# A change to a kernel

A Trainium2 kernel in raw Bass. Each change is traced through the code before it is run; then its result is given, and at the end why.

## The inputs

From the reference program:

~~~python
D_MODEL = 1024
BATCH = 1
SEQ = 256
DEPTH = 2
N_EVEN = (DEPTH + 1) // 2
N_ODD = DEPTH // 2
CHUNK = 128
SGU_WIDTH = 2 * D_MODEL
SGU_GROUPS = 8
SGU_GROUP_DIM = SGU_WIDTH // SGU_GROUPS
RET_HEADS = 4
RET_DK = D_MODEL // RET_HEADS
RET_DV = 2 * RET_DK
RET_QK = RET_HEADS * RET_DK
RET_V = RET_HEADS * RET_DV
RET_IN = 2 * RET_QK + 2 * RET_V
ROPE_BASE = 10000.0
FFN_DIM = ((8 * D_MODEL // 3 + 127) // 128) * 128
N_EXPERTS = 8
TOP_K = 2
EPS = 1e-6
kernel_name = "hybrid_sgu_retention_moe_adaln"
_drawn_inputs = setup_inputs
def setup_inputs(seed: int = 0) -> dict:
    key = jax.random.key(seed)
    ks = jax.random.split(key, 24)
    def nrm(k, shape, std):
        return jax.random.normal(k, shape, jnp.float32) * std
    D = D_MODEL
    x = nrm(ks[0], (BATCH, SEQ, D), 1.0)
    c = nrm(ks[1], (BATCH, D), 1.0)
    offs = jax.random.randint(ks[2], (BATCH, 1), 0, 1024, dtype=jnp.int32)
    positions = jnp.arange(SEQ, dtype=jnp.int32)[None, :] + offs
    return {
        "x": x,
        "c": c,
        "positions": positions,
        "ada_w": nrm(ks[3], (DEPTH, D, 6 * D), 0.5 * D ** -0.5),
        "ada_b": nrm(ks[4], (DEPTH, 6 * D), 0.02),
        "mix_norm_g": 1.0 + nrm(ks[5], (DEPTH, D), 0.02),
        "ffn_norm_g": 1.0 + nrm(ks[6], (DEPTH, D), 0.02),
        "sgu_w_in": nrm(ks[7], (N_EVEN, D, 2 * SGU_WIDTH), D ** -0.5),
        "sgu_ln_g": 1.0 + nrm(ks[8], (N_EVEN, SGU_WIDTH), 0.02),
        "sgu_ln_b": nrm(ks[9], (N_EVEN, SGU_WIDTH), 0.02),
        "sgu_w_s": nrm(ks[10], (N_EVEN, SGU_GROUPS, CHUNK, CHUNK), 0.5 * CHUNK ** -0.5),
        "sgu_b_s": 1.0 + nrm(ks[11], (N_EVEN, SGU_GROUPS, CHUNK), 0.1),
        "sgu_w_out": nrm(ks[12], (N_EVEN, SGU_WIDTH, D), SGU_WIDTH ** -0.5),
        "ffn_w_gate_up": nrm(ks[13], (N_EVEN, D, 2 * FFN_DIM), D ** -0.5),
        "ffn_w_down": nrm(ks[14], (N_EVEN, FFN_DIM, D), FFN_DIM ** -0.5),
        "ret_w_in": nrm(ks[15], (N_ODD, D, RET_IN), D ** -0.5),
        "ret_w_out": nrm(ks[16], (N_ODD, RET_V, D), RET_V ** -0.5),
        "moe_w_router": nrm(ks[17], (N_ODD, D, N_EXPERTS), D ** -0.5),
        "moe_b_router": nrm(ks[18], (N_ODD, N_EXPERTS), 0.01),
        "moe_w_gate_up": nrm(ks[19], (N_ODD, N_EXPERTS, D, 2 * FFN_DIM), D ** -0.5),
        "moe_w_down": nrm(ks[20], (N_ODD, N_EXPERTS, FFN_DIM, D), FFN_DIM ** -0.5),
        "final_norm_g": 1.0 + nrm(ks[21], (D,), 0.02),
    }
def setup_inputs(seed=0):
    import zlib
    import numpy as np
    out = dict(_drawn_inputs(seed))
    spreads = {}
    factors = {'mix_norm_g': 4.195,
     'ffn_norm_g': 3.996,
     'sgu_ln_g': 8.0,
     'sgu_ln_b': 8.0,
     'moe_b_router': 5.045,
     'final_norm_g': 2.743}
    for name, (base, spread) in spreads.items():
        noise = np.random.default_rng([zlib.crc32(name.encode()), seed]).standard_normal(out[name].shape)
        drawn = base * np.exp(spread * noise) if base else spread * noise
        out[name] = __import__('jax').numpy.asarray(drawn.astype(out[name].dtype))
    for name, factor in factors.items():
        out[name] = (out[name] * factor).astype(out[name].dtype)
    return out
~~~

## The kernel

This version passes the check below. Parts that the changes do not touch are left out, as marked.

~~~python
import concourse.bass as bass
from concourse import mybir
from contextlib import ExitStack
import numpy as np
P = 128
D_MODEL = 1024
SEQ = 256
NCH = SEQ // P
KT = D_MODEL // P
SGU = 2 * D_MODEL
HEADS, DK, DV = 4, 256, 512
RET_IN = 2 * HEADS * DK + 2 * HEADS * DV
FFN = ((8 * D_MODEL // 3 + 127) // 128) * 128
NE = 8
EPS = 1e-6
UNIT = 2048
STEPS = FFN // 256
FU = 3 * STEPS
DENSE_RING, MOE_RING, SPLIT_RING = 9, 11, 3
# ... lines 20 to 29 left out
W_SGU_IN = 0
W_SGU_OUT = W_SGU_IN + 16
W_FFN = W_SGU_OUT + 8
W_RET_IN = W_FFN + FU
W_RET_OUT = W_RET_IN + 24
W_MOE = W_RET_OUT + 8
def dense_stream():
    out, a, w = [], 0, 0
    def ada(n):
        nonlocal a
        for _ in range(n):
            out.append(("A", a // 2, a % 2))
            a += 1
    def split(n):
        nonlocal w
        for _ in range(n):
            out.append(("W", w))
            w += 1
# ... lines 48 to 56 left out
        ada(int((k, s) in FFN_ADA))
    split(2)
    for b in range(1, 12):
        split(1)
        ada(int(b == 1))
        split(1)
        ada(1)
    for j in range(8):
        split(1)
        ada(int(j < 4))
    return out
# ... lines 68 to 73 stand in the diff
ADA_BANK = 3
def trunk(nc, t, out):
    f32, f32r, i32, u32 = mybir.dt.float32, mybir.dt.float32r, mybir.dt.int32, mybir.dt.uint32
    ALU, ACT, AX = mybir.AluOpType, mybir.ActivationFunctionType, mybir.AxisListType
    ctx = ExitStack()
    with ctx:
        base = nc.sbuf_base if not callable(nc.sbuf_base) else nc.sbuf_base()
        base = (base + 63) // 64 * 64
        def at(name, shape, dt, off):
            return nc.alloc_sbuf_tensor_at(name, [P, *shape], dt, offset=base + off)
        def sem(name):
            return ctx.enter_context(nc.semaphore(name))
        KB = 1024
# ... lines 87 to 89 left out
        E0 = RAW0 + 9 * 8 * KB
        raw = [at(f"raw{i}", [UNIT], f32, RAW0 + 8 * KB * i) for i in range(MOE_RING)]
        hi = [at(f"hi{i}", [UNIT], f32r, HI0 + 8 * KB * i) for i in range(SPLIT_RING)]
        lo = [at(f"lo{i}", [UNIT], f32r, LO0 + 8 * KB * i) for i in range(SPLIT_RING)]
        x_sb = at("x_sb", [NCH, D_MODEL], f32, X0)
        h_hi = at("h_hi", [KT, SEQ], f32r, HTH0)
        h_lo = at("h_lo", [KT, SEQ], f32r, HTL0)
        a_hi = at("a_hi", [2, 2, SEQ], f32r, ATH0)
        a_lo = at("a_lo", [2, 2, SEQ], f32r, ATL0)
# ... lines 99 to 104 stand in the diff
        sc_t = at("sc_t", [384], f32, E0 + 14 * KB)
        rope_tmp = at("rope_tmp", [2, P], f32, E0 + 14 * KB)
        xn = at("xn", [NCH, D_MODEL], f32, BIG0)
        u_sb = at("u_sb", [NCH, SGU], f32, BIG0)
        v_sb = at("v_sb", [NCH, SGU], f32, BIG0 + 16 * KB)
        bs_rows = at("bs_rows", [P], f32, BIG0 + 12 * KB)
        ws_raw = at("ws_raw", [8, P], f32, BIG0 + 8 * KB)
# ... lines 112 to 119 left out
        mact = at("mact", [2, 1, 256], f32, BIG0 + 22 * KB)
        gval = at("gval", [KT, P], f32, BIG0 + 24 * KB)
# ... lines 122 to 139 left out
        ident, ones, iota, utri = (cst[:, i, :] for i in range(4))
        vecs = little("vecs", [40])
        sc = little("sc", [KT])
        mods = little("mods", [2, 4, KT])
        mulv = little("mulv", [KT])
# ... lines 145 to 168 left out
        assert base + small[0] <= nc.sbuf_usable_end, (base, small[0], nc.sbuf_usable_end)
        bank = [ctx.enter_context(nc.psum_tensor(f"bank{i}", [P, 512], f32)) for i in range(8)]
        raw_full = [sem(f"raw_full{i}") for i in range(MOE_RING)]
# ... lines 172 to 179 stand in the diff
        sc_ready, var_ready, root_ready = sem("sc_ready"), sem("var_ready"), sem("root_ready")
        ws_masked, ws_tr, ws_ready = sem("ws_masked"), sem("ws_tr"), sem("ws_ready")
        x_ready, ss_ready, xn_ready, tr_ready, val_ready, h_hi_ready, h_ready = (
            sem(n) for n in ("x_ready", "ss_ready", "xn_ready", "tr_ready", "val_ready", "h_hi_ready", "h_ready"))
        gelu_done, v_norm, v_ready, fv_done, y_blk = (
            sem(n) for n in ("gelu_done", "v_norm", "v_ready", "fv_done", "y_blk"))
        t_done, at_hi, at_ready, silu_done, act_ready = (
            sem(n) for n in ("t_done", "at_hi", "at_ready", "silu_done", "act_ready"))
        ang_ready, trig_ready, rope_done, qk_tr, qk_ready, ret_act, scores_done, sct_ready, o_done, o_ss, onorm_done, og_done = (
            sem(n) for n in ("ang_ready", "trig_ready", "rope_done", "qk_tr", "qk_ready", "ret_act", "scores_done",
                             "sct_ready", "o_done", "o_ss", "onorm_done", "og_done"))
        router_done, top_ready, exp_done, sel_ready, pos_done, slots_ready = (
            sem(n) for n in ("router_done", "top_ready", "exp_done", "sel_ready", "pos_done", "slots_ready"))
        pick_ready, pick_tr, pick_t_ready, gathered, gval_ready, g_hi_ready, g_ready, y_out, y_split, scattered, yacc_done = (
            sem(n) for n in ("pick_ready", "pick_tr", "pick_t_ready", "gathered", "gval_ready", "g_hi_ready",
                             "g_ready", "y_out", "y_split", "scattered", "yacc_done"))
        dve_seq, fin_ready, yacc_zero, v_scaled = (
            sem(n) for n in ("dve_seq", "fin_ready", "yacc_zero", "v_scaled"))
        T_DENSE = 8 + STEPS + 8
        T_SGU, T_FFN, T_RET = 0, 8, 8 + STEPS
# ... lines 200 to 203 left out
        def _(sp):
# ... lines 205 to 209 left out
            def rows(w, j):
                return w[256 * j:256 * j + 256, :].rearrange("(k p) n -> p k n", p=P)
            def ffn_load(dst, gate_up, down, kind, s, full):
                if kind == "D":
                    sp.dma_start(dst[:].rearrange("p (k n) -> p k n", k=2), rows(down, s)).then_inc(full, 16)
# ... lines 215 to 217 left out
                sp.dma_start(dst[:].rearrange("p (k n) -> p k n", k=8),
                             src[:, 8 * half:8 * half + 8, 256 * s:256 * s + 256]).then_inc(full, 16)
            for k in range(4):
                g = t[("mix_norm_g", "ffn_norm_g")[k % 2]][k // 2]
                sp.dma_start(vecs[:, 8 * k:8 * k + 8], g.rearrange("(p k) -> p k", p=P)).then_inc(s_vec, 16)
            sp.dma_start(vecs[:, 32:40], t["c"].rearrange("a (p k) -> p (a k)", p=P)).then_inc(s_vec, 16)
# ... lines 224 to 230 stand in the diff
                    if half == 0:
                        if k < 2:
                            sp.wait_ge(acc0_zero, 1)
                        else:
                            sp.wait_ge(acc0_used, k - 1)
                        layer, b = divmod(k, 12)
                        sp.dma_start(acc0[0:1, k % 2, :], t["ada_b"][layer:layer + 1, 512 * b:512 * b + 512]) \
                            .then_inc(acc0_full[k % 2], 16)
                    sp.dma_start(slot_n[:].rearrange("p (k n) -> p k n", k=4), ada_source(k, half)).then_inc(full, 16)
                else:
# ... lines 241 to 246 left out
                    elif w < W_FFN:
                        sp.dma_start(slot_n[:].rearrange("p (k n) -> p k n", k=2),
                                     rows(t["sgu_w_out"][0], w - W_SGU_OUT)).then_inc(full, 16)
# ... lines 250 to 256 left out
                    else:
                        sp.dma_start(slot_n[:].rearrange("p (k n) -> p k n", k=2),
                                     rows(t["ret_w_out"][0], w - W_RET_OUT)).then_inc(full, 16)
                if n == 1:
                    sp.dma_start(x_sb[:], t["x"].rearrange("a (c p) n -> p (a c) n", p=P)).then_inc(s_x, 16)
                    sp.dma_start(bs_rows[0:8, :], t["sgu_b_s"][0]).then_inc(s_ws, 16)
# ... lines 263 to 303 left out
        def raw_times(n):
            return 16 * (n // DENSE_RING + 1)
# ... lines 306 to 309 left out
        def _(act):
            copy = ACT.Copy
            roots = [0]
            def take_root(c0, c1):
                act.wait_ge(var_ready, roots[0] + 1)
                nc.scalar.activation(root[:, c0:c1], rstd[:, c0:c1], ACT.Sqrt).then_inc(root_ready, 1)
                roots[0] += 1
            def split(w):
                n = W_AT[w]
                act.wait_ge(raw_full[n % DENSE_RING], raw_times(n))
                if w >= SPLIT_RING:
                    act.wait_ge(units_pe, w - SPLIT_RING + 1)
                nc.scalar.activation(hi[w % SPLIT_RING][:], raw[n % DENSE_RING][:], copy).then_inc(split_hi, 1)
            def moe_split(u, e_units, experts):
                k, w = SLOT_ORDER[u % MOE_RING], W_MOE + u
                act.wait_ge(raw_full[k], moe_raw_times(k, u, experts))
                act.wait_ge(units_pe, e_units + (w - SPLIT_RING + 1))
                nc.scalar.activation(hi[w % SPLIT_RING][:], raw[k][:], copy).then_inc(split_hi, 1)
            def squares(k, c):
                if k == 0:
                    act.wait_ge(s_x, 16)
                else:
                    act.wait_ge(x_ready, 2 * (k - 1) + c + 1)
                nc.scalar.activation(xn[:, c, :], x_sb[:, c, :], ACT.Square, accum_out=ssq[:, c:c + 1]) \
                    .then_inc(ss_ready, 1)
            def norm_hi(k, c):
                for half in range(2):
                    act.wait_ge(val_ready, 4 * k + 2 * c + half + 1)
                    nc.scalar.activation(h_hi[:, 4 * half:4 * half + 4, P * c:P * c + P],
                                         val_t[:, 4 * half:4 * half + 4, P * c:P * c + P], copy).then_inc(h_hi_ready, 1)
# ... lines 340 to 353 left out
            def down_hi(i, psum, free):
                act.wait_ge(t_done, i + 1)
                if free is not None:
                    act.wait_ge(units_pe, free)
                nc.scalar.activation(a_hi[:, (i - T_SGU) % 2, :, :], psum[:].rearrange("p (k n) -> p k n", k=2),
# ... lines 359 to 376 stand in the diff
                split(W_SGU_IN + 2 * b)
                split(W_SGU_IN + 2 * b + 1)
                gating_gelu(b - 1)
                if b == 4:
                    take_root(0, NCH)
# ... lines 382 to 384 left out
            def down_phase(w0, t0, wnext):
                for j in range(1, 8):
                    if j + 1 < 8:
                        split(w0 + j + 1)
                    down_hi(t0 + j, bank[(2, 0)[j % 2]], w0 + j - 1 if j >= 2 else None)
                if wnext is not None:
                    split(wnext)
# ... lines 392 to 394 left out
            def ffn_silu(s, units, a0, tile, chunks, done):
                act.wait_ge(units_pe, units + (ffn_unit("B", s) + 1))
# ... lines 397 to 401 left out
            def ffn_hi(s, units, t0, parity, chunks):
                act.wait_ge(t_done, t0 + (s + 1))
                act.wait_ge(units_pe, units + (ffn_unit("D", s - 2) + 1 if s >= 2 else 0))
                n = P * chunks
                nc.scalar.activation(a_hi[:, parity, :, 0:n], bank[2][:, 0:2 * n].rearrange("p (k n) -> p k n", k=2),
                                     copy).then_inc(at_hi, 1)
# ... lines 408 to 426 left out
            def ret_v(b):
                act.wait_ge(units_pe, W_RET_IN + 2 * b + 2)
                for c in range(NCH):
                    nc.scalar.activation(rv[:, c, 512 * (b - 4):512 * (b - 4) + 512], bank[BLOCK_BANKS[b % 2][c]][:],
                                         copy).then_inc(ret_act, 1)
# ... lines 432 to 455 left out
                if b >= 9:
                    ret_gate(b - 9)
            split(W_RET_OUT)
# ... lines 459 to 485 stand in the diff
                                             copy).then_inc(pick_t_ready, 1)
                    for s2 in range(STEPS):
                        if u == ffn_unit("B", s2) + 2:
                            ffn_silu(s2, units + W_MOE, steps + T_DENSE, mact, 1, None)
                            if s2 >= 1:
                                ffn_hi(s2 - 1, units + W_MOE, steps + T_DENSE, (s2 - 1) % 2, 1)
# ... lines 492 to 508 stand in the diff
            take_root(0, 1)
            act.wait_ge(x_ready, 8)
            nc.scalar.activation(gval[:, :, :], x_sb[:, 1, :].rearrange("p (k n) -> p k n", k=KT), ACT.Square,
                                 accum_out=ssq[:, 1:2]).then_inc(ss_ready, 1)
            take_root(1, 2)
        @block.gpsimd
        def _(pool):
            nc.gpsimd.memset(acc0[:, :, :], 0.0).then_inc(acc0_zero, 1)
# ... lines 517 to 526 left out
            for j in range(4):
                pool.wait_ge(v_norm, 2)
                pool.wait_ge(ln_full[j % 2], 32 * (j // 2 + 1))
                for c in range(NCH):
                    v = v_sb[:, c, 512 * j:512 * j + 512]
                    nc.gpsimd.tensor_tensor(v, v, ln_rows[:, j % 2, 0, :], ALU.mult).then_inc(v_scaled, 1)
# ... lines 533 to 546 left out
        def _(dve):
# ... lines 548 to 564 left out
            def split(w):
                n = W_AT[w]
                dve.wait_ge(split_hi, w + 1)
                if w >= SPLIT_RING:
                    dve.wait_ge(units_pe, w - SPLIT_RING + 1)
                V.tensor_tensor(lo[w % SPLIT_RING][:], raw[n % DENSE_RING][:], hi[w % SPLIT_RING][:].bitcast(f32),
                                ALU.subtract).then_inc(units_dve, 1)
            chain = [None, None]
            def ada(i):
                n = A_AT[i]
                k, half = divmod(i, 2)
                dve.wait_ge(raw_full[n % DENSE_RING], raw_times(n))
                if half == 0:
                    dve.wait_ge(acc0_full[k % 2], 16 * (k // 2 + 1))
                    if k >= 2:
                        dve.wait_ge(acc_summed, k - 1)
                for kk in range(4):
                    for side in range(2):
                        cols = slice(256 * side, 256 * side + 256)
                        a, first = acc[:, k % 2, cols], half == 0 and kk == 0
                        if not first:
                            dve.wait_ge(*chain[side])
                        ins = V.scalar_tensor_tensor(
                            out=a, in0=raw[n % DENSE_RING][:, 512 * kk + 256 * side:512 * kk + 256 * side + 256],
                            scalar=sc[:, 4 * half + kk:4 * half + kk + 1],
                            in1=acc0[:, k % 2, cols] if first else a, op0=ALU.mult, op1=ALU.add)
                        if side == 1 and first:
# ... lines 592 to 599 stand in the diff
                            chain[side] = (dve_seq, seq[0])
            def mod(k):
                dve.wait_ge(acc_summed, k + 1)
                layer, b = divmod(k, 12)
                part, half = divmod(b, 2)
                if part in (2, 5):
                    dst, src = (gate1 if part == 2 else gate2)[:, 512 * half:512 * half + 512], bank[ADA_BANK][:]
                else:
                    i = {0: 0, 1: 1, 3: 2, 4: 3}[part]
                    rows = slice(64 * half, 64 * half + 64)
                    dst, src = mods[rows, layer, i, :], bank[ADA_BANK][rows, 0:KT]
                V.tensor_copy(dst, src).then_inc(mod_ready, 1)
            def normalize(k, c):
                dve.wait_ge(ss_ready, 2 * k + c + 1)
                rsqrt(ssq[:, c:c + 1], c, c + 1, 1.0 / D_MODEL)
                V.tensor_scalar(xn[:, c, :], x_sb[:, c, :], rstd[:, c:c + 1], None, ALU.mult).then_inc(xn_ready, 1)
            def norm_scale(k):
                layer, second = divmod(k, 2)
                dve.wait_ge(mod_ready, 12 * layer + (4 if not second else 10))
# ... lines 619 to 621 left out
            def norm_values(k, c):
                layer, second = divmod(k, 2)
                for half in range(2):
                    j = 2 * c + half
                    dve.wait_ge(tr_ready, 4 * k + j + 1)
                    for q in range(4):
                        kt = 4 * half + q
# ... lines 629 to 632 left out
                if k < 3:
                    for half in range(2):
                        dve.wait_ge(h_hi_ready, 4 * k + 2 * c + half + 1)
                        at4 = (slice(None), slice(4 * half, 4 * half + 4), slice(P * c, P * c + P))
                        V.tensor_tensor(h_lo[at4], val_t[at4], h_hi[at4].bitcast(f32), ALU.subtract).then_inc(h_ready, 1)
            def residual_norm(k, gate, units, w):
# ... lines 639 to 642 left out
                dve.wait_ge(units_pe, units)
# ... lines 644 to 651 left out
            def down_lo(i, psum):
                dve.wait_ge(at_hi, i + 1)
                V.tensor_tensor(a_lo[:, i % 2, :, :], psum[:].rearrange("p (k n) -> p k n", k=2),
                                a_hi[:, i % 2, :, :].bitcast(f32), ALU.subtract).then_inc(at_ready, 1)
            def add_output(gate, c):
                for half in range(2):
                    cols = slice(512 * half, 512 * half + 512)
                    y = out_tmp[:, 2 * c + half, :]
                    link(V.tensor_tensor(y, bank[4 + 2 * c + half][:], gate[:, cols], ALU.mult))
                    last = V.tensor_tensor(x_sb[:, c, cols], x_sb[:, c, cols], y, ALU.add)
                last.then_inc(x_ready, 1)
# ... lines 663 to 677 stand in the diff
            dve.wait_ge(ws_tr, 1)
            V.tensor_copy(bs_t[:], bank[7][:, 0:8])
            V.tensor_copy(ws_t[:, 0:4, :], bank[5][:].rearrange("p (g n) -> p g n", g=4)).then_inc(ws_ready, 1)
# ... lines 681 to 691 left out
            for b in range(1, 8):
# ... lines 693 to 697 left out
                if b - 1 < 4:
                    for c in range(NCH):
                        dve.wait_ge(gelu_done, 2 * (b - 1) + c + 1)
                        ins = V.bn_stats(stats[:, c, b - 1, :], v_sb[:, c, 512 * (b - 1):512 * b])
# ... lines 702 to 760 left out
            for fn in range(2):
                a, turn, dst = trig[:, 1, :, :], rope_tmp[:, :, :], trig[:, fn, :, :]
# ... lines 763 to 839 left out
            for j in range(1, 8):
                if j < 7:
                    split(W_RET_OUT + j + 1)
                if j < 3:
                    ada(45 + j)
                if j == 1:
                    mod(22)
# ... lines 847 to 853 stand in the diff
                link(V.tensor_tensor(logit[:, c, :], bank[c][:, 0:NE], brow[:], ALU.add))
                link(V.max(top[:, c, :], logit[:, c, :]))
                link(V.max_index(topi[:, c, :], top[:, c, :], logit[:, c, :]))
            link(V.tensor_copy(topf[:, :, :], topi[:, :, :]))
            V.tensor_tensor(wts[:, :, 0], top[:, :, 1], top[:, :, 0], ALU.subtract).then_inc(top_ready, 1)
            for c in range(NCH):
                for i in range(2):
                    ins = V.tensor_scalar(oh[:, i, c, :], iota[:, 0:NE], topf[:, c, i:i + 1], None, ALU.is_equal)
            link(ins)
            V.tensor_tensor(m_sel[:, :, :], oh[:, 0, :, :], oh[:, 1, :, :], ALU.add).then_inc(sel_ready, 1)
# ... lines 864 to 881 left out
            def moe_split(u, units):
                k, w = SLOT_ORDER[u % MOE_RING], W_MOE + u
                dve.wait_ge(split_hi, units + (w + 1))
                dve.wait_ge(units_pe, units + (w - SPLIT_RING + 1))
                V.tensor_tensor(lo[w % SPLIT_RING][:], raw[k][:], hi[w % SPLIT_RING][:].bitcast(f32),
                                ALU.subtract).then_inc(units_dve, 1)
            def pick_tokens(e):
                for c in range(NCH):
# ... lines 890 to 904 stand in the diff
                    cols = slice(512 * half, 512 * half + 512)
                    last = V.scalar_tensor_tensor(out=yacc[:, c, cols], in0=bank[b + half][:],
                                                  scalar=gates[:, c, bass.ds(col, 1)], in1=yacc[:, c, cols],
# ... lines 908 to 924 stand in the diff
                    if u == 25:
# ... lines 926 to 932 stand in the diff
                            ffn_act(s2, steps + NCH * STEPS, mact, 1)
                            if s2 >= 1:
                                ffn_lo(s2 - 1, steps + T_DENSE, (s2 - 1) % 2, 1)
# ... lines 936 to 951 stand in the diff
                V.tensor_scalar(slot[:, :, :], slot[:, :, :], float(P), None, ALU.subtract).then_inc(slots_ready, 1)
                dve.wait_ge(slots_ready, 2)
# ... lines 954 to 961 stand in the diff
                V.tensor_tensor(x_sb[:, c, :], x_sb[:, c, :], yacc[:, c, :], ALU.add).then_inc(x_ready, 1)
            dve.wait_ge(s_fing, 16)
            for c in range(NCH):
                dve.wait_ge(ss_ready, 8 + c + 1)
                rsqrt(ssq[:, c:c + 1], c, c + 1, 1.0 / D_MODEL)
                V.scalar_tensor_tensor(out=yacc[:, c, :], in0=x_sb[:, c, :], scalar=rstd[:, c:c + 1], in1=fin_g[:],
                                       op0=ALU.mult, op1=ALU.mult).then_inc(fin_ready, 1)
        @block.tensor
        def _(pe):
            mm, tr = nc.tensor.matmul, nc.tensor.transpose
            def in_part(w, half, b, c):
                wh, wl = hi[w % SPLIT_RING], lo[w % SPLIT_RING]
                for kk in range(4):
                    kt = 4 * half + kk
                    ah, al = h_hi[:, kt, P * c:P * c + P], h_lo[:, kt, P * c:P * c + P]
                    cols = slice(512 * kk, 512 * kk + 512)
# ... lines 978 to 985 left out
            def down_part(w, parity, first, final, c):
                wh, wl = hi[w % SPLIT_RING], lo[w % SPLIT_RING]
                for kk in range(2):
                    ah, al = (a[:, parity, kk, P * c:P * c + P] for a in (a_hi, a_lo))
                    for half in range(2):
                        o = bank[4 + 2 * c + half][:]
                        cols = slice(1024 * kk + 512 * half, 1024 * kk + 512 * half + 512)
# ... lines 993 to 1000 left out
            def last_downs(w, i):
                down_part(w, i % 2, False, False, 0)
                unit_here(w + 1)
                pe.wait_ge(at_ready, i + 2)
                down_part(w + 1, (i + 1) % 2, False, True, 0).then_inc(first_chunk, 1)
# ... lines 1006 to 1013 stand in the diff
                            unit_here(w + half)
# ... lines 1015 to 1020 stand in the diff
                return a[:, c, :].rearrange("p (q k) -> p k q", k=KT)[:, kt, :]
            def norm_transposes(k, c):
                for j in (2 * c, 2 * c + 1):
                    half = j % 2
                    pe.wait_ge(xn_ready, 2 * k + c + 1)
                    for q in range(4):
                        kt = 4 * half + q
                        last = tr(bank[4 + j][:, P * q:P * q + P], tile_of(xn, c, kt), ident)
                    last.then_inc(tr_ready, 1)
            def ada_sum(k):
                pe.wait_ge(units_dve, A_AT[2 * k + 1] + 1)
                if k:
                    pe.wait_ge(mod_ready, k)
                a = acc[:, k % 2, :]
                if (k % 12) // 2 in (2, 5):
                    mm(bank[ADA_BANK][:], ones, a, start=True, stop=True).then_inc(acc_summed, 1)
# ... lines 1037 to 1048 stand in the diff
                for g in range(8):
                    last = tr(bank[5 + g // 4][:, P * (g % 4):P * (g % 4) + P], ws_raw[:, g, :], ident)
                last.then_inc(ws_tr, 1)
# ... lines 1052 to 1084 left out
            def down_phase(w0, t0, src, ready, banks_read, sums):
                for j in range(8):
                    if j % 2 == 0:
                        pe.wait_ge(ready, j // 2 + 1)
                    if j >= 2:
                        pe.wait_ge(at_ready, t0 + j - 1)
                    down_transposes(j, src, (2, 0)[j % 2])
                    if j >= 1:
                        w, i = w0 + j - 1, t0 + j - 1
                        unit_here(w)
                        pe.wait_ge(at_ready, i + 1)
                        if j == 1:
                            pe.wait_ge(banks_read, 4)
                        if j == 7:
                            last_downs(w, i)
                        else:
                            down_unit(w, i % 2, j == 1, False, NCH)
                        if j in sums:
                            ada_sum(sums[j])
            pe.wait_ge(gelu_done, 16)
            down_phase(W_SGU_OUT, T_SGU, u_sb, y_blk, y_blk, {2: 8, 6: 9})
            def ffn_transposes(s, tile, chunks):
                for kk in range(2):
                    for c in range(chunks):
                        n = P * (chunks * kk + c)
                        last = tr(bank[2][:, n:n + P], tile[:, s % 2, c, P * kk:P * kk + P], ident)
                last.then_inc(t_done, 1)
# ... lines 1112 to 1191 left out
            pe.wait_ge(mod_ready, 24)
# ... lines 1193 to 1197 left out
            mm(b3[:, 16:24], ones, m_sel[:, 0, :], start=True, stop=False)
            mm(b3[:, 16:24], ones, m_sel[:, 1, :], start=False, stop=True).then_inc(pos_done, 1)
            pe.wait_ge(slots_ready, 1)
            def gather(n):
                pe.wait_ge(pick_ready, n)
                for kt in range(KT):
# ... lines 1204 to 1210 stand in the diff
                    mm(bank[b + half][:], pick_t[:, c, :], y_hi[:, cols], start=True, stop=False)
# ... lines 1212 to 1228 stand in the diff
                    else:
                        in_unit(w, int(kind == "B"), (s % 2,), 1)
                    if kind == "B" and s:
                        pe.wait_ge(act_ready, steps + (STEPS + s))
                        pe.wait_ge(at_ready, steps + (T_DENSE + s - 1))
                        ffn_transposes(s - 1, mact, 1)
                    if u == 1:
                        pe.wait_ge(y_split, turn + 1)
                        pe.wait_ge(pick_t_ready, one + 1)
                        scatter(0, 6)
                    if u == 3:
                        pe.wait_ge(yacc_done, turn * NCH + 1)
                        scatter(1, 6)
                    if u == 5:
                        for c in range(NCH):
                            last = tr(bank[3][:, P * c:P * c + P], pick[:, c, :], ident)
                        last.then_inc(pick_tr, 1)
                    if u == 27:
                        pe.wait_ge(yacc_done, turn * NCH + 2)
                        gather(turn + 2)
# ... lines 1249 to 1255 stand in the diff
            with pe.Fori(0, NE) as e:
                expert(e * FU, e * STEPS, e, e)
            last_scatter(NE + 1, NE + 1)
# ... lines 1259 to 1292 left out
~~~

## The check

Each version is built for the chip and then run in the instruction-level simulator with its race detector on. The run must end, and the outputs must be finite and agree with the reference within bounds. A version can fail by a data race, a semaphore race, a deadlock, NaN or inf, wrong values, a read of memory that it has not written, or a refusal by the build. The simulator fills memory that was never written with NaN and refuses most reads of bytes that still belong to an earlier tile.

## Change 1, to the kernel above

~~~diff
--- before.py
+++ after.py
@@ -68,6 +68,7 @@
 STREAM = dense_stream()
 N_DENSE = len(STREAM)
 W_AT = {u[1]: n for n, u in enumerate(STREAM) if u[0] == "W"}
+W_AT.update({W_MOE + u: N_DENSE + u for u in range(3)})
 A_AT = {2 * u[1] + u[2]: n for n, u in enumerate(STREAM) if u[0] == "A"}
 SLOT_ORDER = [(N_DENSE + i) % DENSE_RING for i in range(DENSE_RING)] + [9, 10]
 BLOCK_BANKS = [(0, 1), (2, 4)]
@@ -99,6 +100,7 @@
         acc = at("acc", [2, 512], f32, E0)
         acc0 = at("acc0", [2, 512], f32, E0 + 4 * KB)
         gate1 = at("gate1", [D_MODEL], f32, E0 + 8 * KB)
+        rows1 = at("rows1", [2, 512], f32, E0 + 8 * KB)
         ws_t = at("ws_t", [8, P], f32, E0 + 12 * KB)
         trig = at("trig", [2, NCH, P], f32, E0 + 12 * KB)
         squares_o = at("squares_o", [512], f32, E0 + 12 * KB)
@@ -172,8 +174,8 @@
         split_hi, units_dve, units_pe, first_chunk = (
             sem(n) for n in ("split_hi", "units_dve", "units_pe", "first_chunk"))
         acc0_full = [sem(f"acc0_full{i}") for i in range(2)]
-        acc0_zero, acc0_used, acc_summed, mod_ready = (
-            sem(n) for n in ("acc0_zero", "acc0_used", "acc_summed", "mod_ready"))
+        acc0_zero, acc0_used, acc_summed, mod_ready, row_summed, row_copied = (
+            sem(n) for n in ("acc0_zero", "acc0_used", "acc_summed", "mod_ready", "row_summed", "row_copied"))
         s_cst, s_x, s_vec, s_ws, s_pos, s_invf, s_decay, s_wr, s_fing, s_out = (
             sem(n) for n in ("s_cst", "s_x", "s_vec", "s_ws", "s_pos", "s_invf", "s_decay", "s_wr", "s_fing", "s_out"))
         ln_full = [sem(f"ln_full{i}") for i in range(2)]
@@ -224,7 +226,9 @@
             sp.dma_start(cst[:], t["consts"].rearrange("p (k n) -> p k n", k=4)).then_inc(s_cst, 16)
             for n, unit in enumerate(STREAM):
                 slot_n, full = raw[n % DENSE_RING], raw_full[n % DENSE_RING]
-                if n >= DENSE_RING:
+                if DENSE_RING <= n < DENSE_RING + 8:
+                    sp.wait_ge(acc_summed, (n - DENSE_RING) // 2 + 1)
+                elif n >= DENSE_RING:
                     sp.wait_ge(units_dve, n - DENSE_RING + 1)
                 if unit[0] == "A":
                     _, k, half = unit
@@ -359,18 +363,28 @@
                                      copy).then_inc(at_hi, 1)
             act.wait_ge(s_vec, 80)
             nc.scalar.activation(sc[:], vecs[:, 32:40], ACT.Silu).then_inc(sc_ready, 1)
+            def copy_row(k):
+                act.wait_ge(row_summed, k + 1)
+                if k >= 2:
+                    act.wait_ge(acc_summed, k - 1)
+                nc.scalar.activation(rows1[0:1, k % 2, :], bank[k % 3][0:1, :], copy).then_inc(row_copied, 1)
+            copy_row(0)
             act.wait_ge(s_cst, 16)
             root_table()
-            for c in range(NCH):
-                squares(0, c)
-                take_root(c, c + 1)
+            squares(0, 0)
+            take_root(0, 1)
+            copy_row(1)
+            squares(0, 1)
+            take_root(1, 2)
+            copy_row(2)
+            copy_row(3)
             def gating_gelu(b):
                 act.wait_ge(units_pe, W_SGU_IN + 2 * b + 2)
                 for c in range(NCH):
                     dst = (v_sb if b < 4 else u_sb)[:, c, 512 * (b % 4):512 * (b % 4) + 512]
                     nc.scalar.activation(dst, bank[BLOCK_BANKS[b % 2][c]][:], ACT.Gelu_apprx_tanh).then_inc(gelu_done, 1)
+            split(W_SGU_IN)
             norm_hi(0, 0)
-            split(W_SGU_IN)
             split(W_SGU_IN + 1)
             norm_hi(0, 1)
             for b in range(1, 8):
@@ -459,27 +473,31 @@
             ret_gate(3)
             down_hi(T_RET, bank[2], None)
             split(W_RET_OUT + 1)
-            down_phase(W_RET_OUT, T_RET, None)
+            down_phase(W_RET_OUT, T_RET, W_MOE)
             root_table()
-            for c in range(NCH):
-                squares(3, c)
-                take_root(c, c + 1)
+            squares(3, 0)
+            take_root(0, 1)
+            squares(3, 1)
+            take_root(1, 2)
+            split(W_MOE + 1)
+            split(W_MOE + 2)
             nc.scalar.activation(warm[:, 6:7], ones[:, 0:1], ACT.Exp)
             act.wait_ge(top_ready, 1)
             nc.scalar.activation(wts[:, :, 1], wts[:, :, 0], ACT.Exp).then_inc(exp_done, 1)
             nc.scalar.activation(warm[:, 7:8], ones[:, 0:1], ACT.Silu)
             def gathered_hi(n):
-                act.wait_ge(gval_ready, n)
-                nc.scalar.activation(h_hi[:, :, 0:P], gval[:, :, :], copy).then_inc(g_hi_ready, 1)
+                for half in range(2):
+                    kts = slice(4 * half, 4 * half + 4)
+                    act.wait_ge(gval_ready, n * 2 + (half - 1))
+                    nc.scalar.activation(h_hi[:, kts, 0:P], gval[:, kts, :], copy).then_inc(g_hi_ready, 1)
             def take_output(units):
                 act.wait_ge(units_pe, units + W_MOE)
                 for half in range(2):
                     nc.scalar.activation(y_hi[:, 512 * half:512 * half + 512], bank[4 + half][:], copy).then_inc(y_out, 1)
-            def expert(units, experts, steps, one, turn):
+            def expert(units, experts, steps, one, turn, last):
                 for u, kind, s in FFN_ORDER:
-                    moe_split(u, units, experts)
-                    if u == 1:
-                        take_output(units)
+                    if u >= 3:
+                        moe_split(u, units, experts)
                     if u == 7:
                         act.wait_ge(pick_tr, one + 1)
                         nc.scalar.activation(pick_t[:, :, :], bank[3][:, 0:SEQ].rearrange("p (c n) -> p c n", c=NCH),
@@ -492,17 +510,27 @@
                     if u == ffn_unit("B", STEPS - 1) + 2:
                         gathered_hi(turn + 2)
                 ffn_hi(STEPS - 1, units + W_MOE, steps + T_DENSE, (STEPS - 1) % 2, 1)
+                if not last:
+                    moe_split(0, units + FU, experts + 1)
+                    moe_split(1, units + FU, experts + 1)
+                take_output(units + FU)
+                if not last:
+                    moe_split(2, units + FU, experts + 1)
             gathered_hi(1)
-            with act.Fori(0, NE) as e:
-                expert(e * FU, e, e * STEPS, e, e)
-            take_output(NE * FU)
+            take_output(0)
+            with act.Fori(0, NE - 1) as e:
+                expert(e * FU, e, e * STEPS, e, e, False)
+            expert((NE - 1) * FU, NE - 1, (NE - 1) * STEPS, NE - 1, NE - 1, True)
             act.wait_ge(slots_ready, 1)
             n_most = act.value_load(most_i[0:1, 0:1], min_val=0, max_val=SEQ)
             with act.If(n_most > P):
                 gathered_hi(NE + 2)
-                with act.Fori(0, NE) as e:
-                    expert(e * FU + NE * FU, e + NE, e * STEPS + NE * STEPS, e + NE, e + NE + 1)
-                take_output(2 * NE * FU)
+                for u in range(3):
+                    moe_split(u, NE * FU, NE)
+                take_output(NE * FU)
+                with act.Fori(0, NE - 1) as e:
+                    expert(e * FU + NE * FU, e + NE, e * STEPS + NE * STEPS, e + NE, e + NE + 1, False)
+                expert((2 * NE - 1) * FU, 2 * NE - 1, (2 * NE - 1) * STEPS, 2 * NE - 1, 2 * NE, True)
             root_table()
             act.wait_ge(x_ready, 7)
             nc.scalar.activation(fin[:], x_sb[:, 0, :], ACT.Square, accum_out=ssq[:, 0:1]).then_inc(ss_ready, 1)
@@ -592,8 +620,9 @@
                             ins.then_inc(acc0_used, 1)
                             chain[side] = (acc0_used, k + 1)
                         elif side == 1 and kk == 3:
-                            ins.then_inc(units_dve, 1)
-                            chain[side] = (units_dve, n + 1)
+                            both = k < 4
+                            ins.then_inc(units_dve, 2 if both else 1)
+                            chain[side] = (units_dve, n + 2 if both else n + 1)
                         else:
                             seq[0] += 1
                             ins.then_inc(dve_seq, 1)
@@ -663,15 +692,14 @@
             dve.wait_ge(sc_ready, 1)
             for k in range(4):
                 ada(2 * k)
-                ada(2 * k + 1)
                 if k:
                     mod(k - 1)
                     if k < 3:
                         normalize(0, k - 1)
             mod(3)
             norm_scale(0)
+            split(W_SGU_IN)
             norm_values(0, 0)
-            split(W_SGU_IN)
             split(W_SGU_IN + 1)
             norm_values(0, 1)
             ada(8)
@@ -847,7 +875,9 @@
                 if j == 4:
                     mod(23)
                 down_lo(T_RET + j, bank[(2, 0)[j % 2]])
+            split(W_MOE)
             residual_norm(3, gate1, W_MOE, None)
+            split(W_MOE + 1)
             dve.wait_ge(s_wr, 32)
             for c in range(NCH):
                 dve.wait_ge(router_done, c + 1)
@@ -890,15 +920,18 @@
                     last = V.tensor_scalar(pick[:, c, :], iota, slot[:, c, bass.ds(e, 1)], None, ALU.is_equal)
                 last.then_inc(pick_ready, 1)
             def gathered_values(n):
-                dve.wait_ge(gathered, n)
-                for kt in range(KT):
-                    last = V.tensor_scalar(gval[:, kt, :], bank[6 + kt // 4][:, P * (kt % 4):P * (kt % 4) + P],
-                                           mulv[:, kt:kt + 1], mods[:, 1, 2, kt:kt + 1], ALU.mult, ALU.add)
-                last.then_inc(gval_ready, 1)
+                for half in range(2):
+                    dve.wait_ge(gathered, n * 2 + (half - 1))
+                    for kt in range(4 * half, 4 * half + 4):
+                        last = V.tensor_scalar(gval[:, kt, :], bank[6 + half][:, P * (kt % 4):P * (kt % 4) + P],
+                                               mulv[:, kt:kt + 1], mods[:, 1, 2, kt:kt + 1], ALU.mult, ALU.add)
+                    last.then_inc(gval_ready, 1)
             def gathered_lo(n):
-                dve.wait_ge(g_hi_ready, n)
-                V.tensor_tensor(h_lo[:, :, 0:P], gval[:, :, :], h_hi[:, :, 0:P].bitcast(f32),
-                                ALU.subtract).then_inc(g_ready, 1)
+                for half in range(2):
+                    kts = slice(4 * half, 4 * half + 4)
+                    dve.wait_ge(g_hi_ready, n * 2 + (half - 1))
+                    V.tensor_tensor(h_lo[:, kts, 0:P], gval[:, kts, :], h_hi[:, kts, 0:P].bitcast(f32),
+                                    ALU.subtract).then_inc(g_ready, 1)
             def scatter_add(n, c, col, b):
                 dve.wait_ge(scattered, n)
                 for half in range(2):
@@ -908,17 +941,16 @@
                                                   op0=ALU.mult, op1=ALU.add)
                 last.then_inc(yacc_done, 1)
                 dve.wait_ge(yacc_done, n)
-            def output_lo():
+            def output_lo(n):
+                dve.wait_ge(y_out, n * 2)
                 for half in range(2):
                     cols = slice(512 * half, 512 * half + 512)
                     last = V.tensor_tensor(y_lo[:, cols], bank[4 + half][:], y_hi[:, cols].bitcast(f32), ALU.subtract)
                 last.then_inc(y_split, 1)
-            def expert(e, units, steps, one, turn):
+            def expert(e, units, steps, one, turn, final):
                 for u, kind, s in FFN_ORDER:
-                    moe_split(u, units)
-                    if u == 1:
-                        dve.wait_ge(y_out, turn * 2 + 2)
-                        output_lo()
+                    if u >= 3:
+                        moe_split(u, units)
                     if u in (3, 5):
                         c = (u - 3) // 2
                         scatter_add(turn * NCH + (c + 1), c, e, 6)
@@ -926,7 +958,7 @@
                         dve.wait_ge(pick_tr, one + 1)
                         pick_tokens(e + 1)
                     if u == 30:
-                        dve.wait_ge(g_ready, turn + 1)
+                        dve.wait_ge(g_ready, turn * 2 + 2)
                         gathered_values(turn + 2)
                     for s2 in range(STEPS):
                         if u == ffn_unit("B", s2) + 2:
@@ -936,16 +968,23 @@
                     if u == ffn_unit("B", STEPS - 1) + 2:
                         gathered_lo(turn + 2)
                 ffn_lo(STEPS - 1, steps + T_DENSE, (STEPS - 1) % 2, 1)
+                if not final:
+                    moe_split(0, units + FU)
+                    moe_split(1, units + FU)
+                output_lo(turn + 2)
+                if not final:
+                    moe_split(2, units + FU)
             def last_scatter(n):
-                dve.wait_ge(y_out, 2 * (n // NCH + 1))
-                output_lo()
                 scatter_add(n + 1, 0, NE, 6)
                 scatter_add(n + 2, 1, NE, 4)
             pick_tokens(0)
+            split(W_MOE + 2)
             gathered_values(1)
             gathered_lo(1)
-            with dve.Fori(0, NE) as e:
-                expert(e, e * FU, e * STEPS, e, e)
+            output_lo(1)
+            with dve.Fori(0, NE - 1) as e:
+                expert(e, e * FU, e * STEPS, e, e, False)
+            expert(NE - 1, (NE - 1) * FU, (NE - 1) * STEPS, NE - 1, NE - 1, True)
             last_scatter(NCH * NE)
             n_most = dve.value_load(most_i[0:1, 0:1], min_val=0, max_val=SEQ)
             with dve.If(n_most > P):
@@ -954,8 +993,12 @@
                 pick_tokens(0)
                 gathered_values(NE + 2)
                 gathered_lo(NE + 2)
-                with dve.Fori(0, NE) as e:
-                    expert(e, e * FU + NE * FU, e * STEPS + NE * STEPS, e + NE, e + NE + 1)
+                for u in range(3):
+                    moe_split(u, NE * FU)
+                output_lo(NE + 2)
+                with dve.Fori(0, NE - 1) as e:
+                    expert(e, e * FU + NE * FU, e * STEPS + NE * STEPS, e + NE, e + NE + 1, False)
+                expert(NE - 1, (2 * NE - 1) * FU, (2 * NE - 1) * STEPS, 2 * NE - 1, 2 * NE, True)
                 last_scatter(NCH * (2 * NE + 1))
             for c in range(NCH):
                 link(V.tensor_tensor(yacc[:, c, :], yacc[:, c, :], gate2[:], ALU.mult))
@@ -1006,8 +1049,9 @@
                 down_part(w, i % 2, False, False, 1).then_inc(units_pe, 1)
                 down_part(w + 1, (i + 1) % 2, False, True, 1).then_inc(units_pe, 1)
             def first_block(k, w, banks):
+                if k:
+                    norm_transposes(k, 0)
                 for c in range(NCH):
-                    norm_transposes(k, c)
                     pe.wait_ge(h_ready, 4 * k + 2 * c + 2)
                     for half in range(2):
                         if c == 0:
@@ -1015,6 +1059,8 @@
                         last = in_part(w + half, half, banks[c], c)
                         if c == 1:
                             last.then_inc(units_pe, 1)
+                        elif half == 0 and k:
+                            norm_transposes(k, 1)
             def unit_here(w):
                 pe.wait_ge(units_dve, W_AT[w] + 1)
             def tile_of(a, c, kt):
@@ -1037,12 +1083,36 @@
                 else:
                     rows = slice(64 * (k % 2), 64 * (k % 2) + 64)
                     cols = a.rearrange("p (q k) -> p k q", k=KT)
+                    row = rows1[:, k % 2, :].rearrange("p (q k) -> p k q", k=KT)
+                    if k < 4:
+                        pe.wait_ge(row_copied, k + 1)
                     for kt in range(KT):
-                        last = mm(bank[ADA_BANK][rows, kt:kt + 1], cols[:, kt, :], ones[:, 0:1], start=True, stop=True)
+                        o = bank[ADA_BANK][rows, kt:kt + 1]
+                        last = mm(o, cols[:, kt, :], ones[:, 0:1], start=True, stop=k >= 4)
+                        if k < 4:
+                            last = mm(o, row[0:1, kt, :], ones[0:1, 0:1], start=False, stop=True)
                     last.then_inc(acc_summed, 1)
-            pe.wait_ge(s_cst, 16)
+            def row_sum(k):
+                n = A_AT[2 * k + 1]
+                pe.wait_ge(raw_full[n % DENSE_RING], raw_times(n))
+                b = bank[k % 3]
+                if k == 3:
+                    pe.wait_ge(row_copied, 1)
+                for kk in range(4):
+                    last = mm(b[0:1, :], sc[:, 4 + kk:5 + kk], raw[n % DENSE_RING][:, 512 * kk:512 * kk + 512],
+                              start=kk == 0, stop=kk == 3)
+                last.then_inc(row_summed, 1)
+            pe.wait_ge(sc_ready, 1)
             for k in range(4):
-                ada_sum(k)
+                row_sum(k)
+                if k == 0:
+                    pe.wait_ge(s_cst, 16)
+                else:
+                    ada_sum(k - 1)
+                if k == 3:
+                    norm_transposes(0, 0)
+                    norm_transposes(0, 1)
+            ada_sum(3)
             def weights_transposed():
                 pe.wait_ge(ws_masked, 1)
                 tr(bank[7][:, 0:8], bs_rows[0:8, :], ident[0:8, 0:8])
@@ -1204,7 +1274,8 @@
                     for c in range(NCH):
                         last = mm(bank[6 + kt // 4][:, P * (kt % 4):P * (kt % 4) + P], tile_of(xn, c, kt),
                                   pick[:, c, :], start=c == 0, stop=c == NCH - 1)
-                last.then_inc(gathered, 1)
+                    if kt % 4 == 3:
+                        last.then_inc(gathered, 1)
             def scatter(c, b):
                 for half in range(2):
                     cols = slice(512 * half, 512 * half + 512)
@@ -1212,17 +1283,17 @@
                     last = mm(bank[b + half][:], pick_t[:, c, :], y_lo[:, cols], start=False, stop=True)
                 last.then_inc(scattered, 1)
             def expert(units, steps, one, turn):
-                pe.wait_ge(g_ready, turn + 1)
                 for u, kind, s in FFN_ORDER:
                     w = W_MOE + u
+                    if u < 2:
+                        pe.wait_ge(g_ready, turn * 2 + (u + 1))
                     if kind == "A":
                         pe.wait_ge(act_ready, steps + (STEPS + max(0, s - 1)))
                     if kind == "D":
-                        if s == STEPS - 1:
+                        pe.wait_ge(at_ready, steps + (T_DENSE + s + 1))
+                        if s == STEPS - 2:
                             pe.wait_ge(act_ready, steps + (STEPS + STEPS))
-                            pe.wait_ge(at_ready, steps + (T_DENSE + s))
-                            ffn_transposes(s, mact, 1)
-                        pe.wait_ge(at_ready, steps + (T_DENSE + s + 1))
+                            ffn_transposes(s + 1, mact, 1)
                     pe.wait_ge(units_dve, units + (N_DENSE + u + 1))
                     if kind == "D":
                         down_unit(w, s % 2, s == 0, s == STEPS - 1, 1)
@@ -1249,7 +1320,7 @@
             def last_scatter(n, picks):
                 pe.wait_ge(y_split, n)
                 pe.wait_ge(pick_t_ready, picks)
-                pe.wait_ge(gval_ready, n)
+                pe.wait_ge(gval_ready, 2 * n)
                 scatter(0, 6)
                 scatter(1, 4)
             gather(1)
~~~

### Trace

1. The hunks, in order:
 - `W_AT` gains W_MOE..W_MOE+2 at stream places N_DENSE..N_DENSE+2.
 - New `rows1` [2,512] f32 lies at E0+8 KB, gate1's bytes.
 - New semaphores `row_summed` and `row_copied`.
 - SP: for n=9..16 the slot release is `acc_summed` in place of `units_dve`.
 - ACT: `copy_row` (banks 0,1,2 to rows1), root order, split before `norm_hi`, early MoE splits, halved `gathered_hi`, `take_output` moved to the expert's end, last expert peeled.
 - DVE: `units_dve` +2 for k<4, odd ada halves dropped, early splits, halved gather steps, `output_lo(n)` moved.
 - PE: `row_sum`, a two-matmul `ada_sum`, earlier norm transposes, two `gathered` increments, `g_ready` per half, the last transposes moved from D10 to D9.

2. Counting of `units_dve`. DVE runs ada(0),(2),(4),(6); each ends with +2, giving 2,4,6,8. `ada_sum(k)` waits for `A_AT[2k+1]+1` = 2k+2 (the DVE call order needs the eight A units to be places 0..7; the stream lines are left out). The saved chain value n+2 is 2k+2 and agrees. The next half-0 ada starts with `first`, so no stale chain is used. ada(8) again adds 1 in stream order.

3. Are slots 1,3,5,7 released too early? They are read by `row_sum` on PE. For n=10 SP waits for `acc_summed` 1. `ada_sum(0)` raises it after `row_copied` 1, which follows `row_summed` 1, attached to that row's last matmul. The DVE read of slot 0 is covered by the `units_dve` wait in the same `ada_sum`. For n=16 the value is (16-9)//2+1 = 4, covering slot 7. n=17 waits for `units_dve` 9, the unit in slot 8. Every overwrite has an owner that has finished.

4. Start-up as a three-engine cycle.
 - PE: row_sum(0), row_sum(1), ada_sum(0), row_sum(2), ada_sum(1), row_sum(3), ada_sum(2), transposes, ada_sum(3).
 - ACT: copy 0, squares 0, root 0, copy 1, squares 1, root 1, copies 2 and 3.
 - DVE: ada 0, ada 2, mod 0, normalize 0, ada 4, mod 1, normalize 1, ada 6, mod 2, mod 3.

 ada_sum(0) needs only copy 0 and ada 0. Root 0 needs normalize 0, after mod 0, after acc_summed 1: met. ada_sum(1) needs copy 1, after root 0: met. Copy 2 needs root 1, after mod 1, after acc_summed 2: met by ada_sum(1). ada_sum(2) needs copy 2 and mod_ready 2. The transposes need `xn_ready` 1 and 2, given before ada 6. ada_sum(3) needs copy 4 in count and mod_ready 3. No ring of waits forms.

5. Banks and rows1. row_sum(3) returns to bank 0 after `row_copied` 1. copy_row(2) and (3) rewrite rows1 after `acc_summed` 1 and 2, whose sums read those rows. The gate1 alias is first written by mod(4) after acc_summed 5, while the last rows1 read is ada_sum(3), acc_summed 4. Only partition 0 is written, and `row[0:1, kt, :]` reads only partition 0. Bank 3 is rewritten only after `mod_ready` k. The first block's writes to banks 0 and 1 follow `row_copied` 4.

6. Is the new sum right and legal? acc holds half 0 and the bias; `row_sum` contracts `sc[:, 4+kk]` [128,1] with raw [128,512] over kk=0..3 into bank[0:1], one 2 KiB bank. Then per kt one matmul with start, and one with K=1 added. `first_mm` clears only bits, as the Trainium skill's PSUM page states, and each kt column is complete before the next start clears them. A K=1 matmul follows K=128 into one bank. The skill reports collisions for different row tiles within one tiling mode and does not say what a partial-K matmul after a full one does; both begin at row 0 and depend on the same output in issue order. No violation is shown. `sc` is covered by the `sc_ready` wait and `ones` by `s_cst` before the first `ada_sum`.

7. First block. For k=0, transposes write banks 4..7 before `h_ready` is awaited, as those banks' first use in the printed lines. For k>0, `norm_transposes(k,1)` sits after half 0 of chunk 0. It waits for `xn_ready` 2k+2; no unit's `units_pe` is raised until c=1 in either order, so it moves only ahead of a unit wait. Banks 6 and 7 were read by add_output(1) on DVE earlier. That closes.

8. Early MoE splits. Slots are (N_DENSE+u)%9 = SLOT_ORDER[u], and raw_times(N_DENSE+u) counts that slot's loads including the new one. The SP load lines and `moe_raw_times` are left out; the slot agrees. split(W_MOE) waits for units_pe W_MOE-2, given once down unit 5 is done, at j=6 of PE's phase; ACT and DVE reach it after their j=7 down pieces. split(+1) waits for W_MOE-1 and comes after residual_norm on DVE and after the second root on ACT. split(+2) waits for W_MOE. split_hi counts stay in order. Whether hi/lo alias a router buffer cannot be fully seen; the printed layout shows none.

9. Expert loop counts. After the three early splits, each expert does u=3..32 and then the next 0,1,2 with units+33: 33 per trip. Fori(0,7) plus the peeled trip, whose `last`/`final` skips the tail, totals 8×33. In the If, three splits with NE*FU are issued first and the same shape follows. Peeled integers go into `bass.ds`, as pick_tokens(0) and NE already do.

10. `y_out`: take_output(0) gives 2, output_lo(1) waits for 2; trip turn gives 2(turn+2), and output_lo(turn+2) waits for exactly that. y_split is 1+turn at trip start, and PE at u=1 waits for turn+1. After trip 7 it is 9; last_scatter waits for NE+1=9. In the If, output_lo(10) gives 10 and turn=9 waits for 10. Is take_output in the If able to read banks 4/5 during `scatter(1, 4)`? It comes after gathered_hi(NE+2), hence after gval, after PE's gather, which follows the last scatter. y_hi is overwritten only after units_pe of the whole expert, past both scatters on PE. First D of a trip comes after the y_split wait at u=1.

11. Halves of the gather. `gathered`, `gval_ready`, `g_hi_ready` and `g_ready` all reach 2n for round n; half waits are 2n-1 and 2n. PE trip turn uses n=turn+1: 2turn+1 at u=0 (kt 0..3) and 2turn+2 at u=1 (kt 4..7). scatter(0,6) at u=1 comes after the second wait, so banks 6/7 are no longer read. gval's rewrite waits for g_ready 2turn+2. h_hi is overwritten after ffn_silu(10) waited for B10. DVE reads bank 6 while PE fills bank 7, different banks. The `+ (half-1)` of -1 on a register expression is a builder matter with no printed refusal.

12. Transposes at D9. PE waits for at_ready T+10, so bank 2 is free, then act_ready 22. DVE's ffn_act(10) sits at u=B10+2; its moe_split there needs only units three back, hence at most B10-1, and ACT's silu needs B10. With B10 ahead of D9 this is met. The order table is left out; a gather before u=30 and B10+2 inside 33 fit B10=29 and D9=31. The tail splits 0,1 need units FU-3 and FU-2; split 2 needs the whole expert, which needs none of them.

13. No fault follows from the printed lines. The riskiest access is PE's direct read of odd raw slots; `sp.wait_ge(acc_summed, (n - DENSE_RING) // 2 + 1)` behind `row_copied` closes it. Residual doubt lies in omitted layout, the order table and the K=1 accumulate. The forecast is a pass.

Verdict before the run: it passes the check (chance of passing: 80 in 100).

### Result

The version passed the check.

## Why change 1 passed

A near version failed with a data race:

~~~text
PsumBankConflict: PSUM bank conflict (core 0): PE WRITE(bank4) and the earlier Activation READ(bank4) both use PSUM bank 4, partitions 0-31, and nothing orders them: the earlier instruction is Activation instruction #10 and engine PE is only synchronized with Activation instructions through #9.
Prior Instruction I-1124 : ACT Activation wait:S[acc_summed]>=2 out=[dt.float32@rows1_74_set+512:[[1024, 1], [1, 512]]] in=[dt.float32@bank4_set:[[512, 1], [1, 512]], 0, 1, 0] func=ActivationFunctionType.Copy  update:S[row_copied]++1
[cut]
~~~

From that version to this one:

~~~diff
--- before.py
+++ after.py
@@ -368,5 +368,5 @@
                 if k >= 2:
                     act.wait_ge(acc_summed, k - 1)
-                nc.scalar.activation(rows1[0:1, k % 2, :], bank[(0, 1, 2, 4)[k]][0:1, :], copy).then_inc(row_copied, 1)
+                nc.scalar.activation(rows1[0:1, k % 2, :], bank[k % 3][0:1, :], copy).then_inc(row_copied, 1)
             copy_row(0)
             act.wait_ge(s_cst, 16)
@@ -1096,5 +1096,7 @@
                 n = A_AT[2 * k + 1]
                 pe.wait_ge(raw_full[n % DENSE_RING], raw_times(n))
-                b = bank[(0, 1, 2, 4)[k]]
+                b = bank[k % 3]
+                if k == 3:
+                    pe.wait_ge(row_copied, 1)
                 for kk in range(4):
                     last = mm(b[0:1, :], sc[:, 4 + kk:5 + kk], raw[n % DENSE_RING][:, 512 * kk:512 * kk + 512],
~~~

The weak place is the bank that `row_sum(3)` fills and `copy_row(3)` reads. On PE, `norm_transposes(0, 0)` comes after `row_sum(3)` and `ada_sum(2)` but before `ada_sum(3)`. Only `ada_sum(3)` waits for `row_copied` 4, so the transposes, which write `bank[4 + j]` for banks 4 to 7, start knowing only the third copy.

The near version gave k=3 bank 4. Its message names an Activation copy from `bank4` waiting `acc_summed` at 2; that is `copy_row(3)`, whose wait is `k - 1`. The PE write is not named, but after `row_sum(3)` and before the wait in `ada_sum(3)` only `norm_transposes(0, 0)` writes bank 4. "only synchronized ... through #9" fits `ada_sum(2)`, which waits for `row_copied` 3.

Here `bank[k % 3]` moves the row to bank 0, which `norm_transposes` does not touch. Bank 0 is next written by the first block, behind `ada_sum(3)`. Its earlier reader, `copy_row(0)`, is covered by `pe.wait_ge(row_copied, 1)`; `ada_sum(0)`, issued before `row_sum(3)`, already waits for the same value, so the change of bank is the deciding line.

The rule is in the message and on the Trainium skill's PSUM page: two engines on one bank and quadrant must be ordered. What the chip does with the near version was not run.

The trace in hindsight. The forecast was right. Step 5 decided it: row 3 returns to bank 0 "after `row_copied` 1", and the block's writes to banks 0 and 1 "follow `row_copied` 4". Together with step 7's transposes in "banks 4..7", this closes the near version's fault, although step 13 ranked the raw slots as riskier. Step 2 rests on the left-out stream order, step 8 on left-out loads and layout, step 12 on the left-out `FFN_ORDER`. The pass settles for the simulator the K=1 accumulate of step 6 and the -1 on a register expression in step 11.

To carry over. When a PSUM result read by another engine is added ahead of existing work, find the first later write to its bank on PE and check that the wait for that exact read precedes it; a wait for the previous copy is one short.
